# A change to a kernel

A Trainium2 kernel in Tile for eight cores. Each change is traced through the code before it is run; then its result is given, and at the end why.

## The inputs

From the reference program:

~~~python
D_MODEL = 2048
BATCH = 1
SEQ = 1024
DEPTH = 1
PLE_DIM = 256
D_MIX = D_MODEL
D_GLA = D_MIX // 2
D_SB = D_MIX - D_GLA
GLA_HEADS = 4
GLA_DK = (D_GLA // 2) // GLA_HEADS
GLA_DV = D_GLA // GLA_HEADS
GLA_GATE_RANK = 16
GLA_TAU = 16.0
GLA_CHUNK = 64
SB_HEADS = 8
SB_DH = D_SB // SB_HEADS
SB_BLOCK = 128
EPS = 1e-6
GLA_QK = GLA_HEADS * GLA_DK
SPLITS = [GLA_QK, GLA_QK, D_GLA, D_GLA, GLA_GATE_RANK, D_SB, D_SB, D_SB, D_SB]
D_IN = sum(SPLITS)
kernel_name = "hybrid_gla_stickbreaking_parallel_heads"
_drawn_inputs = setup_float32
def setup_float32(seed: int = 0) -> dict:
    key = jax.random.key(0)
    ks = jax.random.split(key, 12)
    f32 = jnp.float32
    x = jax.random.normal(ks[0], (BATCH, SEQ, D_MODEL), f32)
    p = jax.random.normal(ks[1], (DEPTH, BATCH, SEQ, PLE_DIM), f32)
    g_pre = 1.0 + 0.02 * jax.random.normal(ks[2], (DEPTH, D_MODEL), f32)
    w_in = jax.random.normal(ks[3], (DEPTH, D_MODEL, D_IN), f32) * D_MODEL ** -0.5
    w_a2 = jax.random.normal(ks[4], (DEPTH, GLA_GATE_RANK, GLA_QK), f32) * GLA_GATE_RANK ** -0.5
    b_a = 0.1 * jax.random.normal(ks[5], (DEPTH, GLA_QK), f32)
    g_gla_head = 1.0 + 0.02 * jax.random.normal(ks[6], (DEPTH, GLA_DV), f32)
    w_out = jax.random.normal(ks[7], (DEPTH, D_MIX, D_MODEL), f32) * D_MIX ** -0.5
    g_post = 1.0 + 0.02 * jax.random.normal(ks[8], (DEPTH, D_MODEL), f32)
    w_ple_gate = jax.random.normal(ks[9], (DEPTH, D_MODEL, D_MODEL), f32) * D_MODEL ** -0.5
    b_ple_gate = 0.02 * jax.random.normal(ks[10], (DEPTH, D_MODEL), f32)
    w_ple_proj = jax.random.normal(ks[11], (DEPTH, PLE_DIM, D_MODEL), f32) * PLE_DIM ** -0.5
    return {"x": x, "p": p, "g_pre": g_pre, "w_in": w_in, "w_a2": w_a2, "b_a": b_a,
            "g_gla_head": g_gla_head, "w_out": w_out, "g_post": g_post,
            "w_ple_gate": w_ple_gate, "b_ple_gate": b_ple_gate, "w_ple_proj": w_ple_proj}
def setup_float32(seed=0):
    import zlib
    import numpy as np
    out = dict(_drawn_inputs(seed))
    spreads = {}
    factors = {}
    for name, (base, spread) in spreads.items():
        noise = np.random.default_rng([zlib.crc32(name.encode()), seed]).standard_normal(out[name].shape)
        drawn = base * np.exp(spread * noise) if base else spread * noise
        out[name] = __import__('jax').numpy.asarray(drawn.astype(out[name].dtype))
    for name, factor in factors.items():
        out[name] = (out[name] * factor).astype(out[name].dtype)
    return out
def setup_inputs():
    return {k: jnp.asarray(v).astype(jnp.bfloat16) for k, v in setup_float32(0).items()}
~~~

## The kernel

This version passes the check below.

~~~python
import concourse.bass as bass
from concourse import mybir
from concourse.kernels.custom_comms.mesh import (
    tile_mesh_allgather_device,
    tile_mesh_alltoall_device,
)
from contextlib import ExitStack
F32 = mybir.dt.float32
BF = mybir.dt.bfloat16
ACT = mybir.ActivationFunctionType
OP = mybir.AluOpType
GROUPS = [list(range(8))]
P = 128
EPS = 1e-6
KB = 1024
CL = 1e17
def input_shard_spec():
    return {
        "p": (None, None, ("core_a", "core_b", "hbm"), None),
        "w_a2": (None, None, ("core_a", "core_b")),
        "b_a": (None, ("core_a", "core_b")),
        "g_gla_head": (None, "hbm"),
    }
def kernel(tc, ins, outs):
    with ExitStack() as es:
        build(tc, ins, outs, es)
class Filler:
    def __init__(self):
        self.q = []
    def add(self, g):
        self.q.append(g)
    def run(self, n):
        while n > 0 and self.q:
            try:
                next(self.q[0])
                n -= 1
            except StopIteration:
                self.q.pop(0)
    def drain(self):
        self.run(10 ** 9)
    def drain_first(self, k):
        left = len(self.q) - k
        while len(self.q) > max(left, 0):
            try:
                next(self.q[0])
            except StopIteration:
                self.q.pop(0)
def build(tc, ins, outs, es):
    nc = tc.nc
    x, p_in, w_in = ins["x"], ins["p"], ins["w_in"]
    out = outs[0]
    pid = nc.sync.partition_id()
    head = pid // 2
    const = es.enter_context(tc.tile_pool(name="const", bufs=1))
    big = es.enter_context(tc.tile_pool(name="big", bufs=1))
    att = es.enter_context(tc.tile_pool(name="att", bufs=1))
    work = es.enter_context(tc.tile_pool(name="work", bufs=2))
    mmp = es.enter_context(tc.tile_pool(name="mm", bufs=4, space=bass.MemoryType.PSUM))
    zzp = es.enter_context(tc.tile_pool(name="zz", bufs=2, space=bass.MemoryType.PSUM))
    trp = es.enter_context(tc.tile_pool(name="tr", bufs=1, space=bass.MemoryType.PSUM))
    pop = es.enter_context(tc.tile_pool(name="po", bufs=1, space=bass.MemoryType.PSUM))
    def mm(w=512, name="mm"):
        return mmp.tile([P, w], F32, name=name, tag="mm")
    wr = w_in[0].rearrange("(k p) c -> p k c", p=P)
    def wload(dst, off):
        nc.sync.dma_start(out=dst, in_=wr[:, :, bass.ds(off, dst.shape[-1])])
    xt = [big.tile([P, 2048], BF, name=f"x{i}", tag="x", bufs=3, offset=65 * KB) for i in range(8)]
    def xload(i):
        nc.sync.dma_start(out=xt[i][:], in_=x[0, i * P:(i + 1) * P, :])
    wA = big.tile([P, 16, 128], BF, name="wA", offset=52 * KB)
    wB = big.tile([P, 16, 144], BF, name="wB", offset=56 * KB)
    wC = big.tile([P, 16, 128], BF, name="wC", offset=61 * KB)
    wqk = big.tile([P, 16, 256], BF, name="wqk", offset=44 * KB)
    wsg = big.tile([P, 16, 128], BF, name="wsg", offset=40 * KB)
    wgqk = big.tile([P, 16, 256], BF, name="wgqk", offset=32 * KB)
    xT = big.tile([P, 16, 1024], BF, name="xT", offset=0)
    gprow = const.tile([16, P], BF, name="gprow")
    xload(0)
    nc.scalar.dma_start(out=gprow[:], in_=ins["g_pre"][0].rearrange("(k p) -> k p", p=P))
    wload(wA[:], pid * P + 5136)
    xload(1)
    xload(2)
    wload(wB[:, :, 0:128], pid * P + 1024)
    nc.sync.dma_start(out=wB[:, :, 128:144], in_=wr[:, :, 3072:3088])
    xload(3)
    wload(wqk[:, :, 0:128], pid * P + 3088)
    wload(wqk[:, :, 128:256], pid * P + 4112)
    for i in range(4, 8):
        xload(i)
    wa2 = const.tile([16, P], BF, name="wa2")
    nc.scalar.dma_start(out=wa2[:], in_=ins["w_a2"][0])
    ba = const.tile([P, 1], BF, name="ba")
    nc.scalar.dma_start(out=ba[:], in_=ins["b_a"][0].rearrange("(p o) -> p o", o=1))
    wload(wgqk[:, :, 0:128], head * P)
    wload(wgqk[:, :, 128:256], head * P + 512)
    wload(wsg[:], pid * P + 6160)
    wload(wC[:], pid * P + 2048)
    ghead = const.tile([P, P], BF, name="ghead")
    nc.sync.dma_start(out=ghead[:], in_=ins["g_gla_head"][0:1, :].broadcast_to([P, P]))
    wov = ins["w_out"][0].rearrange("(k p) c -> p k c", p=P)
    wos = [big.tile([P, 2048], BF, name=f"wos{k}", offset=(77 + 4 * k) * KB) for k in range(8)]
    for k in range(8):
        nc.sync.dma_start(out=wos[k][:], in_=wov[:, 8 + k, :])
    pin = const.tile([P, 256], BF, name="pin")
    nc.sync.dma_start(out=pin[:], in_=p_in[0, 0])
    wple = big.tile([P, 2, 2048], BF, name="wple", offset=65 * KB)
    nc.sync.dma_start(out=wple[:], in_=ins["w_ple_proj"][0].rearrange("(k p) c -> p k c", p=P))
    ident = const.tile([P, P], BF, name="ident")
    ones_pp = const.tile([P, P], BF, name="ones_pp")
    nc.gpsimd.memset(ones_pp[:], 1.0)
    zreg = nc.gpsimd.to_reg(0.0)
    nc.gpsimd.affine_select(ident[:], ones_pp[:], [[-1, P]], OP.is_equal, zreg, base=0, channel_multiplier=1)
    mhalf = const.tile([P, 4], F32, name="mhalf")
    nc.gpsimd.memset(mhalf[:], -0.5)
    identf = const.tile([P, P], F32, name="identf")
    nc.gpsimd.tensor_copy(identf[:], ident[:])
    onesf = const.tile([P, P], F32, name="onesf")
    nc.gpsimd.memset(onesf[:], 1.0)
    pen0 = work.tile([P, P], BF, name="pen0", bufs=1)
    nc.gpsimd.memset(pen0[:], -1e30)
    pen = const.tile([P, P], BF, name="pen")
    nc.gpsimd.affine_select(pen[:], pen0[:], [[1, P]], OP.is_ge, zreg, base=0, channel_multiplier=-1)
    keep = const.tile([P, P], BF, name="keep")
    nc.gpsimd.affine_select(keep[:], ones_pp[:], [[1, P]], OP.is_ge, zreg, base=0, channel_multiplier=-1)
    zeros = const.tile([P, 1], BF, name="zeros")
    nc.gpsimd.memset(zeros[:], 0.0)
    cmask = const.tile([P, 8, P], BF, name="cmask")
    nc.gpsimd.memset(cmask[:], 1.0)
    nc.gpsimd.memset(cmask[:, :, 0:1], 0.0)
    S = att.tile([P, 8, P], BF, name="S")
    nc.gpsimd.memset(S[:], 0.0)
    vsb = att.tile([P, 8, P], BF, name="vsb")
    vg = att.tile([P, 8, P], BF, name="vg")
    gateg = att.tile([P, 8, P], BF, name="gateg")
    lrT = att.tile([16, 1024], BF, name="lrT")
    lr = att.tile([P, 8, 16], BF, name="lr")
    rs = const.tile([P, 8], F32, name="rs")
    rsp = const.tile([P, 8], F32, name="rsp")
    rsn = const.tile([P, 8], F32, name="rsn")
    rrow = att.tile([P, 1024], F32, name="rrow")
    scale = float(128 ** -0.5)
    def pow_rstd(dst, ssq, n, width, name):
        r = work.tile([P, width], F32, name=name)
        nc.vector.tensor_scalar(r[:], ssq, 1.0 / n, EPS, OP.mult, OP.add)
        nc.gpsimd.tensor_tensor(dst, r[:], mhalf[:, 0:width], OP.pow)
    es.enter_context(tc.manual_schedule(engines={mybir.EngineType.PE}))
    gT = trp.tile([P, 16], BF, name="gTp", tag="tr")
    nc.tensor.transpose(gT[:], gprow[:], ident[0:16, 0:16])
    gpre = const.tile([P, 16], BF, name="gpre")
    nc.vector.tensor_copy(gpre[:], gT[:])
    rr = [None]
    def xprep(i):
        ss = work.tile([P, 1], F32, name="ss")
        junk = big.tile([P, 2048], BF, name="junk", tag="junk", offset=117 * KB)
        nc.scalar.activation(junk[:], xt[i][:], ACT.Square, accum_out=ss[:])
        pow_rstd(rs[:, i:i + 1], ss[:], 2048, 1, "pre")
        nc.gpsimd.tensor_scalar(rsp[:, i:i + 1], rs[:, i:i + 1], scale, None, OP.mult)
        nc.gpsimd.tensor_scalar(rsn[:, i:i + 1], rs[:, i:i + 1], -scale, None, OP.mult)
        for h in range(2):
            tp = zzp.tile([P, 8, P], BF, name="tp", tag="zz")
            for k in range(8):
                nc.tensor.transpose(tp[:, k, :], xt[i][:, (h * 8 + k) * P:(h * 8 + k + 1) * P], ident[:])
            dst = xT[:, h * 8:(h + 1) * 8, i * P:(i + 1) * P]
            nc.vector.tensor_tensor(dst, tp[:], gpre[:, h * 8:(h + 1) * 8].unsqueeze(2).broadcast_to([P, 8, P]), OP.mult)
    def rrow_part(i):
        dg = work.tile([P, P], F32, name="dg")
        nc.vector.tensor_scalar(dg[:], identf[:], rs[:, i:i + 1], None, OP.mult)
        if i % 4 == 0:
            rr[0] = pop.tile([P, 512], F32, name="rr", tag="po")
        nc.tensor.matmul(rr[0][:, (i % 4) * P:(i % 4 + 1) * P], onesf[:], dg[:], start=True, stop=True)
        if i % 4 == 3:
            nc.scalar.copy(rrow[:, (i - 3) * P:(i + 1) * P], rr[0][:])
    def projN(wt, i, width):
        ps = mm(width, "psN")
        for k in range(16):
            nc.tensor.matmul(ps[:], xT[:, k, i * P:(i + 1) * P], wt[:, k, :], start=(k == 0), stop=(k == 15))
        return ps
    def projA(i):
        ps = projN(wA, i, 128)
        nc.scalar.mul(vsb[:, i, :], ps[:], rs[:, i:i + 1])
    def projB(i):
        ps = projN(wB, i, 144)
        nc.scalar.mul(vg[:, i, :], ps[:, 0:128], rs[:, i:i + 1])
        nc.scalar.mul(lr[:, i, :], ps[:, 128:144], rs[:, i:i + 1])
    def genT(wt, c0, n, evac):
        ps = mm(512, "psT")
        for k in range(16):
            nc.tensor.matmul(ps[:], wt[:, k, c0:c0 + P], xT[:, k, n * 512:(n + 1) * 512], start=(k == 0), stop=(k == 15))
            if k % 4 == 3 and k < 15:
                yield
        evac(ps, slice(n * 512, (n + 1) * 512))
        yield
    def allof(g):
        for _ in g:
            pass
    qT = att.tile([P, 1024], BF, name="qT")
    kT = att.tile([P, 1024], BF, name="kT")
    sgT = att.tile([P, 1024], BF, name="sgT")
    gqT = att.tile([P, 1024], BF, name="gqT")
    gkT = att.tile([P, 1024], BF, name="gkT")
    def ev_q(ps, sl):
        nc.scalar.copy(qT[:, sl], ps[:])
    def ev_k(ps, sl):
        nc.vector.tensor_tensor(kT[:, sl], ps[:], rrow[:, sl], OP.mult)
    def ev_gq(ps, sl):
        nc.scalar.mul(gqT[:, sl], ps[:], scale)
    def ev_gk(ps, sl):
        nc.vector.tensor_tensor(gkT[:, sl], ps[:], rrow[:, sl], OP.mult)
    def ev_sg(ps, sl):
        u = work.tile([P, 512], BF, name="u", tag="h1")
        nc.vector.tensor_tensor(u[:], ps[:], rrow[:, sl], OP.mult)
        sg = work.tile([P, 512], BF, name="sgs", tag="h2", bufs=1)
        nc.scalar.activation(sg[:], u[:], ACT.Sigmoid)
        nc.vector.tensor_tensor(sgT[:, sl], u[:], sg[:], OP.mult)
    for i in range(4):
        xprep(i)
        projA(i)
        if i >= 1:
            rrow_part(i - 1)
    rrow_part(3)
    for i in range(4):
        projB(i)
    allof(genT(wqk, 0, 0, ev_q))
    allof(genT(wqk, 128, 0, ev_k))
    for i in range(4, 8):
        xprep(i)
        projA(i)
        projB(i)
        if i >= 5:
            rrow_part(i - 1)
    rrow_part(7)
    tl = trp.tile([16, 1024], BF, name="tl", tag="tr")
    for i in range(8):
        nc.tensor.transpose(tl[:, i * P:(i + 1) * P], lr[:, i, :], ident[:])
    nc.vector.tensor_copy(lrT[:], tl[:])
    allof(genT(wqk, 0, 1, ev_q))
    ba32 = const.tile([P, 1], F32, name="ba32")
    nc.vector.tensor_copy(ba32[:], ba[:])
    a1 = big.tile([P, 1024], F32, name="a1", tag="f4", bufs=2, offset=109 * KB)
    a2 = big.tile([P, 1024], F32, name="a2", tag="f4", bufs=2, offset=109 * KB)
    for n in range(2):
        pa = mm(512, "pa")
        sl = slice(n * 512, (n + 1) * 512)
        nc.tensor.matmul(pa[:], wa2[:], lrT[:, sl], start=True, stop=True)
        nc.scalar.activation(a2[:, sl], pa[:], ACT.Abs, bias=ba32[:, 0:1])
        nc.vector.tensor_scalar(a1[:, sl], pa[:], ba32[:, 0:1], 0.0, OP.add, OP.min)
    nc.scalar.preload_act_table_set("natural_log_exp_and_others")
    nc.scalar.activation(a2[:], a2[:], ACT.Exp, scale=-1.0)
    nc.scalar.activation(a2[:], a2[:], ACT.Ln, bias=1.0)
    nc.vector.tensor_tensor(a1[:], a1[:], a2[:], OP.subtract)
    B = att.tile([P, 8, P], F32, name="B")
    nc.vector.tensor_tensor_scan(B[:].rearrange("p c t -> p (c t)"), cmask[:].rearrange("p c t -> p (c t)"), a1[:], 0.0, OP.mult, OP.add)
    IT = 1.0 / 16.0
    dec = att.tile([P, 8, 1], F32, name="dec")
    nc.scalar.activation(dec[:], B[:, :, P - 1:P], ACT.Exp, scale=IT)
    ei = att.tile([P, 8, P], BF, name="ei")
    nc.scalar.activation(ei[:], B[:], ACT.Exp, scale=IT)
    e0 = att.tile([P, 8, P], BF, name="e0")
    d0 = big.tile([P, 8, P], F32, name="d0", tag="f4", bufs=2, offset=109 * KB)
    nc.vector.tensor_tensor(d0[:], B[:, :, P - 1:P].broadcast_to([P, 8, P]), B[:], OP.subtract)
    nc.scalar.activation(e0[:], d0[:], ACT.Exp, scale=IT)
    eq = att.tile([P, 8, P], BF, name="eq")
    dq = big.tile([P, 8, P], F32, name="dq", tag="f4", bufs=2, offset=109 * KB)
    for s in range(4):
        ref = B[:, :, s * 32 + 15:s * 32 + 16].broadcast_to([P, 8, 32])
        nc.vector.tensor_tensor(dq[:, :, s * 32:(s + 1) * 32], B[:, :, s * 32:(s + 1) * 32], ref, OP.subtract)
    nc.scalar.activation(eq[:], dq[:], ACT.Exp, scale=IT)
    nc.vector.tensor_scalar(eq[:], eq[:], CL, None, OP.min)
    ek = []
    for s in range(4):
        wdt = (s + 1) * 32
        ref = B[:, :, s * 32 + 15:s * 32 + 16].broadcast_to([P, 8, wdt])
        dk = big.tile([P, 8, wdt], F32, name="dk", tag="f4", bufs=2, offset=109 * KB)
        nc.vector.tensor_tensor(dk[:], ref, B[:, :, 0:wdt], OP.subtract)
        e = att.tile([P, 8, wdt], BF, name=f"ek{s}")
        nc.scalar.activation(e[:], dk[:], ACT.Exp, scale=IT)
        nc.vector.tensor_scalar(e[:, :, s * 32:wdt], e[:, :, s * 32:wdt], CL, None, OP.min)
        ek.append(e)
    allof(genT(wqk, 128, 1, ev_k))
    F = Filler()
    for n in range(2):
        F.add(genT(wgqk, 0, n, ev_gq))
        F.add(genT(wgqk, 128, n, ev_gk))
    for n in range(2):
        F.add(genT(wsg, 0, n, ev_sg))
    def genC(i):
        ps = projN(wC, i, 128)
        u = work.tile([P, P], BF, name="uc")
        nc.vector.tensor_scalar(u[:], ps[:], rs[:, i:i + 1], None, OP.mult)
        sg = work.tile([P, P], BF, name="sgc")
        nc.scalar.activation(sg[:], u[:], ACT.Sigmoid)
        gt = work.tile([P, P], BF, name="gtc")
        nc.gpsimd.tensor_tensor(gt[:], u[:], ghead[:], OP.mult)
        nc.vector.tensor_tensor(gateg[:, i, :], gt[:], sg[:], OP.mult)
        yield
    for i in range(8):
        F.add(genC(i))
    pw = att.tile([P, 2048], BF, name="pw")
    def gen_pw():
        tp = trp.tile([P, 2, P], BF, name="tpp", tag="tr")
        for k in range(2):
            nc.tensor.transpose(tp[:, k, :], pin[:, k * P:(k + 1) * P], ident[:])
        pT = const.tile([P, 2, P], BF, name="pT")
        nc.vector.tensor_copy(pT[:], tp[:])
        yield
        for n in range(4):
            ps = mm(512, "pw_ps")
            for k in range(2):
                nc.tensor.matmul(ps[:], pT[:, k, :], wple[:, k, n * 512:(n + 1) * 512], start=(k == 0), stop=(k == 1))
            nc.scalar.copy(pw[:, n * 512:(n + 1) * 512], ps[:])
            yield
    osb = att.tile([P, 8, P], BF, name="osb")
    ws, kaps = {}, {}
    def sb_z(i):
        n = (i + 1) * P
        lq = qT[:, i * P:(i + 1) * P]
        kap = big.tile([P, 1024], F32, name="kap", tag="f4", bufs=2, offset=109 * KB)
        beta = big.tile([P, 1024], BF, name="beta", tag="b2", bufs=2, offset=117 * KB)
        for b in range(0, n, 512):
            e = min(n, b + 512)
            z = zzp.tile([P, 512], F32, name="z", tag="zz")
            last = e == n
            nc.tensor.matmul(z[:, 0:e - b], lq, kT[:, b:e], start=True, stop=not last, skip_group_check=True)
            if last:
                nc.tensor.matmul(z[:, n - P - b:n - b], ident[:], pen[:], start=False, stop=True, skip_group_check=True)
            nc.scalar.activation(kap[:, b:e], z[:, 0:e - b], ACT.Sigmoid, scale=rsn[:, i:i + 1])
            nc.scalar.activation(beta[:, b:e], z[:, 0:e - b], ACT.Sigmoid, scale=rsp[:, i:i + 1])
        R = big.tile([P, 1026], BF, name="R", tag="R", offset=125 * KB)
        nc.gpsimd.memset(R[:, n + 1:n + 2], 1.0)
        nc.vector.tensor_tensor_scan(R[:, 1:n + 1][:, ::-1], kap[:, 0:n][:, ::-1], zeros[:, 0:1].broadcast_to([P, n]), 1.0, OP.mult, OP.add)
        w = big.tile([P, 1024], BF, name="w", tag="w", offset=128 * KB)
        nc.vector.tensor_tensor(w[:, 0:n], beta[:, 0:n], R[:, 2:n + 2], OP.mult)
        ws[i] = w
    wTs = {}
    def sb_t(i):
        w = ws.pop(i)
        tp = trp.tile([P, 8, P], BF, name="tpw", tag="tr")
        for j in range(i + 1):
            nc.tensor.transpose(tp[:, j, :], w[:, j * P:(j + 1) * P], ident[:])
        wT = big.tile([P, 8, P], BF, name="wT", tag="c2", bufs=2, offset=121 * KB)
        nc.scalar.copy(wT[:, 0:i + 1, :], tp[:, 0:i + 1, :])
        wTs[i] = wT
    def sb_pv(i):
        wT = wTs.pop(i)
        po = pop.tile([P, P], F32, name="po", tag="po")
        for j in range(i + 1):
            nc.tensor.matmul(po[:], vsb[:, j, :], wT[:, j, :], start=(j == 0), stop=(j == i))
        nc.scalar.copy(osb[:, i, :], po[:])
    q3 = gqT[:].rearrange("p (c t) -> p c t", c=8)
    k3 = gkT[:].rearrange("p (c t) -> p c t", c=8)
    ksT = att.tile([P, 8, P], BF, name="ksT")
    stb = att.tile([P, 8, P], BF, name="stb")
    def gla_state():
        nc.vector.tensor_tensor(e0[:], k3, e0[:], OP.mult)
        tp = trp.tile([P, 8, P], BF, name="tpk", tag="tr")
        for c in range(8):
            nc.tensor.transpose(tp[:, c, :], e0[:, c, :], ident[:])
        nc.scalar.copy(ksT[:], tp[:])
        yield
        pk = None
        stp = None
        for c in range(7):
            if c % 4 == 0:
                pk = pop.tile([P, 4, P], F32, name="pk", tag="po")
                for d in range(c, min(c + 4, 7)):
                    nc.tensor.matmul(pk[:, d % 4, :], ksT[:, d, :], vg[:, d, :], start=True, stop=True)
            stc = work.tile([P, P], F32, name="stc")
            if c == 0:
                nc.vector.tensor_copy(stc[:], pk[:, 0, :])
            else:
                nc.vector.scalar_tensor_tensor(stc[:], stp[:], dec[:, c, 0:1], pk[:, c % 4, :], OP.mult, OP.add)
            nc.gpsimd.tensor_copy(stb[:, c, :], stc[:])
            stp = stc
            if c == 3:
                yield
        yield
    def gla_scores():
        nc.vector.tensor_tensor(eq[:], q3, eq[:], OP.mult)
        nc.vector.tensor_tensor(ei[:], q3, ei[:], OP.mult)
        for s in range(4):
            wdt = (s + 1) * 32
            nc.vector.tensor_tensor(ek[s][:], k3[:, :, 0:wdt], ek[s][:], OP.mult)
        for hh in range(2):
            S_ps = zzp.tile([P, 4, P], F32, name="S_ps", tag="zz")
            cs = slice(hh * 4, hh * 4 + 4)
            for s in range(4):
                wdt = (s + 1) * 32
                for c in range(4):
                    cc = hh * 4 + c
                    nc.tensor.matmul(S_ps[0:wdt, c, s * 32:wdt], ek[s][:, cc, :], eq[:, cc, s * 32:wdt], start=True, stop=True)
            for s in range(4):
                wdt = (s + 1) * 32
                if s:
                    nc.scalar.copy(S[0:s * 32, cs, s * 32:wdt], S_ps[0:s * 32, :, s * 32:wdt])
                nc.vector.tensor_tensor(S[s * 32:wdt, cs, s * 32:wdt], S_ps[s * 32:wdt, :, s * 32:wdt],
                                        keep[s * 32:wdt, s * 32:wdt].unsqueeze(1).broadcast_to([32, 4, 32]), OP.mult)
            yield
    og = att.tile([P, 8, 130], BF, name="og")
    def gla_out():
        for hh in range(2):
            po = pop.tile([P, 4, P], F32, name="pog", tag="po")
            for c4 in range(4):
                c = hh * 4 + c4
                nc.tensor.matmul(po[:, c4, :], S[:, c, :], vg[:, c, :], start=True, stop=(c == 0))
                if c:
                    nc.tensor.matmul(po[:, c4, :], ei[:, c, :], stb[:, c - 1, :], start=False, stop=True)
            for c4 in range(4):
                c = hh * 4 + c4
                junk2 = work.tile([P, P], BF, name="junk2")
                ssg = work.tile([P, 1], F32, name="ssg")
                nc.scalar.activation(junk2[:], po[:, c4, :], ACT.Square, scale=rs[:, c:c + 1], accum_out=ssg[:])
                nc.gpsimd.tensor_copy(og[:, c, 128:129], ssg[:])
                nc.gpsimd.tensor_tensor(og[:, c, 129:130], ssg[:], og[:, c, 128:129], OP.subtract)
                nc.vector.scalar_tensor_tensor(og[:, c, 0:128], po[:, c4, :], rs[:, c:c + 1], gateg[:, c, :], OP.mult, OP.mult)
            yield
    rsb = att.tile([P, 8, P], BF, name="rsb")
    rg = att.tile([P, 8, 130], BF, name="rg")
    for i in range(10):
        if i < 8:
            sb_z(i)
        F.run(2)
        if 1 <= i < 9:
            sb_t(i - 1)
        F.run(2)
        if i >= 2:
            sb_pv(i - 2)
    of = osb[:].rearrange("p c t -> p (c t)")
    nc.vector.tensor_tensor(of, of, sgT[:], OP.mult)
    tile_mesh_alltoall_device(tc, rsb[:], osb[:], replica_groups=GROUPS)
    for _ in gla_state():
        F.run(1)
    for _ in gla_scores():
        F.run(1)
    F.drain()
    for _ in gla_out():
        pass
    tile_mesh_alltoall_device(tc, rg[:], og[:], replica_groups=GROUPS)
    allof(gen_pw())
    wog = [big.tile([P, 2048], BF, name=f"wog{k}", offset=(44 + 4 * k) * KB) for k in range(8)]
    for k in (0, 1, 2, 3, 4, 5, 6, 7):
        nc.sync.dma_start(out=wog[k][:], in_=wov[:, k, :])
    wgv = ins["w_ple_gate"][0].rearrange("(k p) c -> p k c", p=P)
    wgs = [big.tile([P, 2048], BF, name=f"wg{k}", offset=(4 * k if k < 11 else 109 + 4 * (k - 11)) * KB) for k in range(16)]
    mix = [mm(512, f"mix{n}") for n in range(4)]
    for k in range(8):
        for n in range(4):
            nc.tensor.matmul(mix[n][:], rsb[:, k, :], wos[k][:, n * 512:(n + 1) * 512], start=(k == 0), stop=False)
    for k in range(11):
        nc.sync.dma_start(out=wgs[k][:], in_=wgv[:, k, :])
    xown = big.tile([P, 2048], BF, name="xown", offset=89 * KB)
    nc.sync.dma_start(out=xown[:], in_=x[0, bass.ds(pid * P, P), :])
    gpost = big.tile([P, 2048], BF, name="gpost", offset=93 * KB)
    nc.sync.dma_start(out=gpost[:], in_=ins["g_post"][0:1, :].broadcast_to([P, 2048]))
    bple = big.tile([1, 2048], BF, name="bple", offset=97 * KB)
    nc.sync.dma_start(out=bple[:], in_=ins["b_ple_gate"][0:1, :])
    for k in range(11, 16):
        nc.sync.dma_start(out=wgs[k][:], in_=wgv[:, k, :])
    sq = work.tile([P, 4], F32, name="sq4")
    nc.vector.reduce_sum(sq[:], rg[:, :, 128:130].rearrange("p (h two) o -> p h two o", two=2), axis=mybir.AxisListType.XY)
    rh = work.tile([P, 4], F32, name="rh")
    pow_rstd(rh[:], sq[:], 256, 4, "hd")
    diag = work.tile([P, 4, P], BF, name="diag", bufs=1)
    for h in range(4):
        nc.vector.tensor_scalar(diag[:, h, :], ident[:], rh[:, h:h + 1], None, OP.mult)
    gTt = att.tile([P, 8, P], BF, name="gTt")
    for h in range(2):
        tg = zzp.tile([P, 4, P], F32, name="tg", tag="zz")
        for k in range(4):
            kk = h * 4 + k
            nc.tensor.matmul(tg[:, k, :], rg[:, kk, 0:128], diag[:, kk // 2, :], start=True, stop=True)
        if h == 0:
            nc.vector.tensor_copy(gTt[:, 0:4, :], tg[:])
        else:
            nc.scalar.copy(gTt[:, 4:8, :], tg[:])
    for k in range(8):
        for n in range(4):
            nc.tensor.matmul(mix[n][:], gTt[:, k, :], wog[k][:, n * 512:(n + 1) * 512], start=False, stop=(k == 7))
    s4 = work.tile([P, 4], F32, name="s4")
    for n in range(4):
        jk = work.tile([P, 512], BF, name="jk", tag="h2", bufs=1)
        nc.scalar.activation(jk[:], mix[n][:], ACT.Square, accum_out=s4[:, n:n + 1])
    s1 = work.tile([P, 1], F32, name="s1")
    nc.vector.reduce_sum(s1[:], s4[:], axis=mybir.AxisListType.X)
    rp = work.tile([P, 1], F32, name="rp")
    pow_rstd(rp[:], s1[:], 2048, 1, "post")
    h_sb = big.tile([P, 2048], BF, name="h_sb", offset=77 * KB)
    hT = big.tile([P, 16, P], BF, name="hT", offset=81 * KB)
    for n in range(4):
        sl = slice(n * 512, (n + 1) * 512)
        t1 = work.tile([P, 512], BF, name="t1", tag="h1")
        nc.vector.scalar_tensor_tensor(t1[:], mix[n][:], rp[:, 0:1], gpost[:, sl], OP.mult, OP.mult)
        nc.vector.tensor_tensor(h_sb[:, sl], t1[:], xown[:, sl], OP.add)
        tp = zzp.tile([P, 4, P], BF, name="tph", tag="zz")
        for k in range(4):
            nc.tensor.transpose(tp[:, k, :], h_sb[:, n * 512 + k * P:n * 512 + (k + 1) * P], ident[:])
        nc.scalar.copy(hT[:, n * 4:(n + 1) * 4, :], tp[:])
    y = big.tile([P, 2048], BF, name="y", offset=85 * KB)
    ga = [mm(512, f"ga{n}") for n in range(4)]
    def gate_mm(n, k):
        if k == 0:
            nc.tensor.matmul(ga[n][:], ones_pp[0:1, :], bple[0:1, n * 512:(n + 1) * 512], start=True, stop=False)
        nc.tensor.matmul(ga[n][:], hT[:, k, :], wgs[k][:, n * 512:(n + 1) * 512], start=False, stop=(k == 15))
    def gate_out(n):
        sl = slice(n * 512, (n + 1) * 512)
        sgm = work.tile([P, 512], BF, name="sgm", tag="h1")
        nc.scalar.activation(sgm[:], ga[n][:], ACT.Sigmoid)
        t2 = work.tile([P, 512], BF, name="t2")
        nc.vector.tensor_tensor(t2[:], sgm[:], pw[:, sl], OP.mult)
        nc.vector.tensor_tensor(y[:, sl], t2[:], h_sb[:, sl], OP.add)
    for k in range(16):
        for n in range(2):
            gate_mm(n, k)
    gate_out(0)
    gate_out(1)
    for n in (2, 3):
        for k in range(16):
            gate_mm(n, k)
        gate_out(n)
    every = big.tile([P, 8, 2048], BF, name="every", offset=44 * KB)
    tile_mesh_allgather_device(tc, every[:], y[:], "R p f -> S p R f", replica_groups=GROUPS)
    nc.sync.dma_start(out=out[0].rearrange("(r p) f -> p r f", p=P), in_=every[:])
~~~

## The check

Each version is built for the chip and then run in the instruction-level simulator with its race detector on. The run must end, and the outputs must be finite and agree with the reference within bounds. A version can fail by a data race, a semaphore race, a deadlock, NaN or inf, wrong values, a read of memory that it has not written, or a refusal by the build. The simulator fills memory that was never written with NaN and refuses most reads of bytes that still belong to an earlier tile. Tile gives a tile its slot at its first write; tiles of one tag take their slots in the order in which the code first writes them, while other ready work may be reordered; a deadlock over slots is found when the kernel is built. The race detector takes semaphore waits and drains, with what follows from them, as order. Queue order serves between TensorE's matmuls and transposes, except in the row-tile case below; on another engine it does not order a compute instruction's write after an earlier compute instruction's read, whatever the distance. It also counts as data races, when nothing orders them, two engines on one PSUM bank and 32-partition quadrant, reads included; two matmuls from different row tiles of one tiling mode into one bank and quadrant; and two Pool instructions in which different Q7 cores both read or both write the same 16 partitions, the cores being counted from each operand's start partition. A wait on an engine's compute instruction covers its earlier compute instructions. Most reads of SBUF or PSUM bytes last written under another tensor's name are refused, padding included.

## Change 1, to the kernel above

~~~diff
--- before.py
+++ after.py
@@ -1,9 +1,9 @@
 import concourse.bass as bass
 from concourse import mybir
 from concourse.kernels.custom_comms.mesh import (
-    tile_mesh_allgather_device,
     tile_mesh_alltoall_device,
 )
+from concourse.libnrt import CoreAddress, get_dma_mask_from_physical, logical_to_physical_core_id
 from contextlib import ExitStack
 F32 = mybir.dt.float32
 BF = mybir.dt.bfloat16
@@ -24,6 +24,16 @@
 def kernel(tc, ins, outs):
     with ExitStack() as es:
         build(tc, ins, outs, es)
+def route(arm, dst):
+    base = arm.logical - arm.logical % 8
+    phys = logical_to_physical_core_id(base + dst, arm.node_id_4)
+    to = CoreAddress.from_physical(phys)
+    return to.pnc, to.rid, get_dma_mask_from_physical(arm.pa.phys % 128, phys % 128)
+def route_in(arm, src, dst):
+    base = arm.logical - arm.logical % 8
+    a = logical_to_physical_core_id(base + src, arm.node_id_4)
+    b = logical_to_physical_core_id(base + dst, arm.node_id_4)
+    return get_dma_mask_from_physical(a % 128, b % 128)
 class Filler:
     def __init__(self):
         self.q = []
@@ -507,15 +517,24 @@
         t2 = work.tile([P, 512], BF, name="t2")
         nc.vector.tensor_tensor(t2[:], sgm[:], pw[:, sl], OP.mult)
         nc.vector.tensor_tensor(y[:, sl], t2[:], h_sb[:, sl], OP.add)
-    for k in range(16):
-        for n in range(2):
-            gate_mm(n, k)
-    gate_out(0)
-    gate_out(1)
-    for n in (2, 3):
-        for k in range(16):
-            gate_mm(n, k)
-        gate_out(n)
     every = big.tile([P, 8, 2048], BF, name="every", offset=44 * KB)
-    tile_mesh_allgather_device(tc, every[:], y[:], "R p f -> S p R f", replica_groups=GROUPS)
-    nc.sync.dma_start(out=out[0].rearrange("(r p) f -> p r f", p=P), in_=every[:])
+    ov = out[0].rearrange("(r p) f -> p r f", p=P)
+    with tc.collective(replica_groups=GROUPS, shared_outs=[every[:]], sems=4) as cc:
+        for n in range(4):
+            for k in range(16):
+                gate_mm(n, k)
+            gate_out(n)
+        for arm in tc.SwitchCoreId([mybir.EngineType.Pool, mybir.EngineType.SP], n=512):
+            me = arm.logical % 8
+            if not me:
+                cc.wait_entry_barrier(synchronizes=[every[:, 1:8, :]])
+            got = sum(bin(route_in(arm, r, 0)).count("1") for r in range(1, 8))
+            for n in range(4):
+                sl = slice(n * 512, (n + 1) * 512)
+                if me:
+                    pnc, rid, mask = route(arm, 0)
+                    cc.remote_dma(every[:, me, sl], y[:, sl], remote_sem=cc.sems[n], pid=pnc, routing_id=rid, dma_engine_mask=mask)
+                else:
+                    cc.wait_inc(cc.sems[n], got, acquire=[every[:, 1:8, sl]])
+                    nc.sync.dma_start(out=ov[:, 0, sl], in_=y[:, sl])
+                    nc.sync.dma_start(out=ov[:, 1:8, sl], in_=every[:, 1:8, sl])
~~~

### Trace

1. The hunks, in order.
 - Imports: `tile_mesh_allgather_device` goes; `CoreAddress`, `get_dma_mask_from_physical` and `logical_to_physical_core_id` come.
 - `route` and `route_in`: build-time helpers; `route` returns a core address and a DMA engine mask, `route_in` a DMA engine mask.
 - Gate loop: n = 0 and n = 1 were interleaved over k and are now done one n at a time. It touches `ga[0..3]` (tag "mm", four PSUM banks), `y`, and tag "h1".
 - `every`: same name, shape and offset, now a `shared_outs` entry of a `tc.collective` with four semaphores.
 - `SwitchCoreId` arms: cores 1 to 7 send four column slices of `y` into core 0's `every`. Core 0 waits on `cc.sems[n]` and writes `out`.
 - The last allgather and the store of all of `every` on each core go.

2. Gate order. `ga` holds four [P, 512] F32 tiles of 2 KiB each in the four slots of "mm", which `mix` held before. `mix[n]` is last read by `t1` for that n, before any `gate_mm` in the code. For n = 0, k = 0 the bias matmul has `start=True`, then sixteen matmuls follow with `start=False`, the last with `stop=True`. Middle trip n = 1, k = 8 adds to bank 1 of the four only. Last trip n = 3, k = 15 stops the group. Each bank has one group, so no `start` clears another group's bits. The operands `hT` and `wgs[k]` are unchanged. Nothing breaks here.

3. Bytes of `every`. 8 × 2048 × 2 = 32768 bytes from 44 KB, so 44 to 76 KB. `wog[k]` lies at (44 + 4k) KB, 4 KB each: `wog[0]` at 44, `wog[7]` at 72 to 76. The two ranges are the same. `wgs[0..10]` end at 44 KB; `wos[0]`, later `h_sb`, begins at 77 KB; `y` is at 85 to 89 KB. So the only recent user of the bytes is `wog`, which `nc.tensor.matmul(mix[n][:], gTt[:, k, :], wog[k]...)` reads on every core. A write into core 0's `every` has to come after core 0's last such matmul.

4. Counts on the semaphores. `got` sums the set bits of the masks for routes r → 0, r = 1 to 7; each sender passes the mask from `route(arm, 0)`, built from its physical number and core 0's. With the same mask, each sender's increments should match its term if every engine in the mask posts one. The helper code inside `remote_dma` is left out. Slice n uses `cc.sems[n]` alone, one wait for the total of all seven senders, so an early share of slice 1 cannot satisfy the wait for slice 0. A partial sum cannot reach `got` either. By the printed lines the counts agree.

5. Indices. Sender me = 1 writes `every[:, 1, 0:512]` for n = 0; me = 4, n = 2 writes `every[:, 4, 1024:1536]`; me = 7, n = 3 writes `every[:, 7, 1536:2048]`. Core 0 stores `ov[:, 1:8, sl]` from the same places and `ov[:, 0, sl]` from its own `y`. Row 0 of `every` is neither written nor read. All 8 row blocks of `out` on core 0 get four slices. Each source `y[:, sl]` is written by `gate_out(n)` before it in the code, and Tile tracks that local read after write.

6. Output on cores 1 to 7. The old code stored `out` on all cores; now only the arm with `me == 0` does. Does the check read `out` of other cores? That is not in the printed lines, so nothing is rested on it.

7. Who orders a sender's write after core 0's reads? The removed `tile_mesh_allgather_device` carried its own entry synchronisation between cores, inside code not printed. The new code has one line for it: `cc.wait_entry_barrier(synchronizes=[every[:, 1:8, :]])`, under `if not me:`. It therefore runs on core 0 only.

8. The direction of that wait. A barrier on entry lets a core learn that its peers have arrived. Core 0 is the receiver; it learns that cores 1 to 7 are inside the collective. The party that must learn something is the sender: that core 0 has finished with bytes 44 to 76 KB. In the arm for me = 1 the trip n = 0 goes straight from `route(arm, 0)` to `cc.remote_dma(every[:, me, sl], y[:, sl], ...)`. The arm has no wait on a signal from core 0.

9. Could other dependencies close it? Sender 1's DMA waits for its own `y[:, 0:512]`, which needs its own `hT`, its own `mix`, and `rg` from the second alltoall. The last thing it needs from core 0 is core 0's part of `rg`, sent from `og`. Core 0 issues its `wog` matmuls only after its own `rg`, through `gTt`. So the chain reaches core 0 at its `og` send, before the `wog` matmuls begin. Core 0's loads of `wog[k]`, which write the same bytes, are not covered by it either. Local Tile tracking on sender 1 knows only sender 1's own `wog`.

10. Middle trip as a schedule. Take core 0 late by some microseconds in its `wog` loop at k = 4, with `wog[5]` at 64 KB still to be read. Core 5 finishes `gate_out(0)` and writes `every[:, 5, 0:512]`, at 44 + 5·4 = 64 KB, bytes 0 to 1024 of that slot. That is the moving operand of core 0's `mix[0]` at k = 5. In typical timing core 0 is done by then, because the sender still has its post-norm and first gate group to do; so values may well come out right. The race detector does not go by timing: it takes waits and what follows from them as order, and none leads from core 0's matmul to core 5's DMA.

11. Can `remote_dma` itself hold back until the receiver's ready signal? Its body is left out. That a separate call named `wait_entry_barrier` exists, taking the regions it covers, suggests that the wait is explicit. If the builder insisted on that call ahead of a remote write, a refusal would come earlier; no printed line shows such a test.

12. Remaining places. Core 0's store of `every[:, 1:8, sl]` follows `cc.wait_inc(..., acquire=[every[:, 1:8, sl]])`, so its read comes after the full count. SBUF to DRAM from SP and SBUF to SBUF remote copies are legal paths, and no DMA transpose is in the program, so the Trainium skill's page on debugging hangs, which warns of transposes meeting remote writes, does not apply. Core 0's barrier wait is met if each core signals on entering the collective, which all do; no circular wait is visible, since senders wait for nothing from core 0.

13. Weighing. Counts, slices, PSUM groups and space hold. The one fault is the barrier taken by the receiver alone: the remote writes into 44 to 76 KB of core 0 have no order after its loads and reads of `wog`. It exists on every schedule as a missing order, whatever the timing. The forecast is a data race between a peer's remote DMA into `every` and core 0's use of `wog`, with the unprinted body of `remote_dma` as the main doubt.

Verdict before the run: it fails with a data race (chance of passing: 27 in 100).

### Result

The version passed the check.

## Why change 1 passed

A near version read memory that it had not written, or went out of bounds:

~~~text
concourse.bass_interp.WorkerFailure: Worker process crashed during simulation: 2 (exit code 1), 4 (exit code 1), 5 (exit code 1)
Worker 2 raised RuntimeError: Attempt to read data for sbuf tensor every_1845 (id: 257) accessed memory that's potentially conflicting with
- wog1_1642 (line 449, id: 211)
- wog2_1643 (line 449, id: 212)
- wog3_1644 (line 449, id: 213)
- wog4_1645 (debug: Some(O
~~~

From that version to this one:

~~~diff
--- before.py
+++ after.py
@@ -525,8 +525,9 @@
                 gate_mm(n, k)
             gate_out(n)
-        for arm in tc.SwitchCoreId([mybir.EngineType.Pool], n=512):
+        for arm in tc.SwitchCoreId([mybir.EngineType.Pool, mybir.EngineType.SP], n=512):
             me = arm.logical % 8
             if not me:
                 cc.wait_entry_barrier(synchronizes=[every[:, 1:8, :]])
+            got = sum(bin(route_in(arm, r, 0)).count("1") for r in range(1, 8))
             for n in range(4):
                 sl = slice(n * 512, (n + 1) * 512)
@@ -534,11 +535,6 @@
                     pnc, rid, mask = route(arm, 0)
                     cc.remote_dma(every[:, me, sl], y[:, sl], remote_sem=cc.sems[n], pid=pnc, routing_id=rid, dma_engine_mask=mask)
-            for n in range(4):
-                sl = slice(n * 512, (n + 1) * 512)
-                got = 0 if me else sum(bin(route_in(arm, r, 0)).count("1") for r in range(1, 8))
-                if got:
+                else:
                     cc.wait_inc(cc.sems[n], got, acquire=[every[:, 1:8, sl]])
-        for n in range(4):
-            sl = slice(n * 512, (n + 1) * 512)
-            nc.sync.dma_start(out=ov[:, 0, sl], in_=y[:, sl])
-            nc.sync.dma_start(out=ov[:, 1:8, sl], in_=every[:, 1:8, sl])
+                    nc.sync.dma_start(out=ov[:, 0, sl], in_=y[:, sl])
+                    nc.sync.dma_start(out=ov[:, 1:8, sl], in_=every[:, 1:8, sl])
~~~

The easiest break is a read of `every` on a core that nobody writes to. Only core 0 receives: cores 1 to 7 run `cc.remote_dma(every[:, me, sl], y[:, sl], ...)` and their own `every` gets no data. The passing version puts both stores under `else:`, so only core 0 reads `every[:, 1:8, sl]`, after `cc.wait_inc(cc.sems[n], got, acquire=[every[:, 1:8, sl]])`. That line by default executes nothing; it makes this core's later reads of the acquired region wait for the count. `SP` joins the `SwitchCoreId` list with the `nc.sync` stores.

The near version stored after the arms, on every core. `every[:, 1:8]` spans 48 to 76 KB, the bytes of `wog1` to `wog7`; the message refuses a read of `every_1845` and lists `wog1`, `wog2`, `wog3`, `wog4` before it is cut off, with no `wog0`. Workers 2, 4 and 5 are likely senders. The check's rule decides: most reads of bytes last written under another tensor's name are refused, and this read of `every` is one of them.

The other risk is a peer's write over core 0's `wog`. `shared_outs=[every[:]]` names the destination to the collective, and a collective sends ready signals for which its peers wait. Likely these order the remote writes after core 0's `wog` matmuls; the clean race detector agrees, but the helper's body is not printed.

On a chip. No chip run of this version is shown, and a pass in the simulator leaves that open.

The trace in hindsight. Step 7 went wrong: "The new code has one line for it" took `cc.wait_entry_barrier` as the only ordering. `with tc.collective(replica_groups=GROUPS, shared_outs=[every[:]], sems=4) as cc` also declares the buffer that peers write, and ready signals awaited by peers belong to a collective. Steps 8, 10 and 13 then treated the absence of a printed wait in the sender's arm as the absence of order, although step 11 had left that open. Step 9 is right about the data dependencies, but they were not the only order. Step 12's "senders wait for nothing from core 0" falls likewise. Step 12's conclusion that core 0's read comes after the full count holds, because `acquire=` on that line holds the read.

No step asked which cores read `every` without receiving into it. Step 6 came near, noting that only `me == 0` stores, but looked only at `out`. The `else:` and the overlap found in step 3 showed the hazard and its closure. The ranges and the one-semaphore-per-slice argument recount correctly.

To carry over. When an allgather becomes a gather to one core, check that every read of the shared buffer sits in the receiving core's arm under an `acquire=`. Before calling a remote write unordered, ask what `shared_outs=` and the collective's ready signals order.
